# A change to a kernel

A Trainium2 kernel in raw Bass. Each change is traced through the code before it is run; then its result is given, and at the end why.

## The inputs

From the reference program:

~~~python
D_MODEL = 1024
BATCH = 1
SEQ = 512
DEPTH = 2
DEC_BATCH = 8
DEC_SEQ = 8
PAST_LEN = 4096
PAGE_SIZE = 128
EXPAND = 2
D_MIX = EXPAND * D_MODEL
D_SSD = D_MIX // 2
D_RET = D_MIX // 4
D_POOL = D_MIX // 4
SSD_HEAD_DIM = 64
SSD_HEADS = D_SSD // SSD_HEAD_DIM
SSD_GROUPS = 2
SSD_HPG = SSD_HEADS // SSD_GROUPS
SSD_STATE = 128
CONV_WIDTH = 4
CONV_DIM = D_SSD + 2 * SSD_GROUPS * SSD_STATE
SSD_CHUNK = 128
RET_HEADS = 8
RET_HEAD_DIM = D_RET // RET_HEADS
RET_CHUNK = 128
ROPE_BASE = 10000.0
POOL_WINDOWS = (2, 4, 8, 16)
POOL_GROUPS = len(POOL_WINDOWS)
POOL_GROUP_DIM = D_POOL // POOL_GROUPS
POOL_BUF = max(POOL_WINDOWS) - 1
EPS = 1e-6
IN_SIZES = (D_SSD, CONV_DIM, SSD_HEADS, D_RET, D_RET, D_RET, D_RET, D_POOL, D_POOL)
D_IN_PROJ = sum(IN_SIZES)
kernel_name = "hymba_style_ssd_retention_pool_decoder_step"
_drawn_inputs = setup_inputs
def setup_inputs(seed: int = 0) -> dict:
    key = jax.random.key(seed)
    ks = jax.random.split(key, 20)
    f32 = jnp.float32
    nrm = lambda k, s: jax.random.normal(k, s, f32)
    x_prompt = nrm(ks[0], (BATCH, SEQ, D_MODEL))
    x_sample = nrm(ks[1], (DEC_BATCH, DEC_SEQ, D_MODEL))
    state_ssm = 0.1 * nrm(ks[2], (DEPTH, DEC_BATCH, SSD_HEADS, SSD_HEAD_DIM, SSD_STATE))
    state_conv = nrm(ks[3], (DEPTH, DEC_BATCH, CONV_WIDTH - 1, CONV_DIM))
    state_ret = 0.1 * nrm(ks[4], (DEPTH, DEC_BATCH, RET_HEADS, RET_HEAD_DIM, RET_HEAD_DIM))
    state_pool = nrm(ks[5], (DEPTH, DEC_BATCH, POOL_BUF, D_POOL))
    norm_w = 1.0 + 0.02 * nrm(ks[6], (DEPTH, D_MODEL))
    w_in = nrm(ks[7], (DEPTH, D_MODEL, D_IN_PROJ)) * D_MODEL ** -0.5
    conv_w = nrm(ks[8], (DEPTH, CONV_WIDTH, CONV_DIM)) * CONV_WIDTH ** -0.5
    conv_b = 0.02 * nrm(ks[9], (DEPTH, CONV_DIM))
    dt0 = jnp.exp(jax.random.uniform(ks[10], (DEPTH, SSD_HEADS), f32, math.log(1e-3), math.log(1e-1)))
    dt_bias = dt0 + jnp.log(-jnp.expm1(-dt0))
    a_log = jnp.log(jax.random.uniform(ks[11], (DEPTH, SSD_HEADS), f32, 1.0, 16.0))
    d_skip = 1.0 + 0.1 * nrm(ks[12], (DEPTH, SSD_HEADS))
    ssd_norm_w = 1.0 + 0.02 * nrm(ks[13], (DEPTH, D_SSD))
    ret_norm_w = 1.0 + 0.02 * nrm(ks[14], (DEPTH, D_RET))
    pool_w = nrm(ks[15], (DEPTH, POOL_GROUPS, POOL_GROUP_DIM, POOL_GROUP_DIM)) * POOL_GROUP_DIM ** -0.5
    pool_scale = 1.0 + 0.1 * nrm(ks[16], (DEPTH, D_POOL))
    w_out = nrm(ks[17], (DEPTH, D_MIX, D_MODEL)) * D_MIX ** -0.5
    final_norm_w = 1.0 + 0.02 * nrm(ks[18], (D_MODEL,))
    return {"x_prompt": x_prompt, "x_sample": x_sample,
            "state_ssm": state_ssm, "state_conv": state_conv, "state_ret": state_ret, "state_pool": state_pool,
            "norm_w": norm_w, "w_in": w_in, "conv_w": conv_w, "conv_b": conv_b,
            "dt_bias": dt_bias, "a_log": a_log, "d_skip": d_skip,
            "ssd_norm_w": ssd_norm_w, "ret_norm_w": ret_norm_w,
            "pool_w": pool_w, "pool_scale": pool_scale, "w_out": w_out, "final_norm_w": final_norm_w}
def setup_inputs(seed=0):
    import zlib
    import numpy as np
    out = dict(_drawn_inputs(seed))
    spreads = {}
    factors = {'ssd_norm_w': 3.532, 'ret_norm_w': 22.563, 'final_norm_w': 8.461, 'pool_scale': 5.128}
    for name, (base, spread) in spreads.items():
        noise = np.random.default_rng([zlib.crc32(name.encode()), seed]).standard_normal(out[name].shape)
        drawn = base * np.exp(spread * noise) if base else spread * noise
        out[name] = __import__('jax').numpy.asarray(drawn.astype(out[name].dtype))
    for name, factor in factors.items():
        out[name] = (out[name] * factor).astype(out[name].dtype)
    return out
~~~

## The kernel

This version passes the check below. Parts that the changes do not touch are left out, as marked.

~~~python
from contextlib import ExitStack
import numpy as np
import concourse.bass as bass
from concourse import mybir
F32 = mybir.dt.float32
F32R = mybir.dt.float32r
ALU = mybir.AluOpType
ACT = mybir.ActivationFunctionType
P = 128
DEPTH = 2
D_MODEL = 1024
SEQ = 512
NB, NT = 8, 8
SMP = NB * NT
TOK = SEQ + SMP
HALF = TOK // 2
KT = D_MODEL // P
HEADS = 16
HD = 64
PAIRS = HEADS // 2
GROUPS = 2
CH = 128
TILES = SEQ // CH + 1
RH = 8
RP = RH // 2
CW = 4
CONV_CHUNKS = 12
WINDOWS = (2, 4, 8, 16)
PB = 15
PAST = 4096
EPS = 1e-6
U_V = 0
U_Q = U_V + RP
U_K = U_Q + RP
U_CONV = U_K + RP
U_POOL = U_CONV + CONV_CHUNKS
U_GRET = U_POOL + 4
U_GPOOL = U_GRET + RP
U_Z = U_GPOOL + 4
U_OUT = U_Z + PAIRS
LAG = 4
# ... lines 42 to 48 stand in the diff
Y_AT = {0: (0, 1, 2), 1: (3, 4, 5), 2: (6, 7)}
RAW = 2
STRIPS = 4
def seq_of(q, i):
    return 4 * (i % 2) + 2 * (i // 2) + q
RET_SEQ_OF = [n // 2 + NB // 2 * (n % 2) for n in range(NB)]
SEQ_OF = [seq_of(q, i) for q in range(2) for i in range(STRIPS)]
S_STK = U_CONV - 1
S_RET = U_CONV
S_RST = S_RET + 2 * TILES
S_SSD = S_RST + NB // 2
S_SST = S_SSD + 2 * TILES
S_GATE = S_SST + NB // 2
S_RN = S_GATE - 1
S_PL = S_RN + 1
S_RL = S_GATE + 2
S_NORM = U_OUT
POOL_SLOTS = (U_POOL, U_POOL + 1, S_SSD + 2, S_SSD + 4)
assert S_SST == U_GPOOL + 4 and S_RL + 1 < U_OUT and S_SST >= U_Z and S_GATE + PAIRS // 2 <= U_OUT
HALO = 3 + SEQ + NB * (3 + NT)
CVO = HALO - 3
PHALO = PB + SEQ + NB * (PB + NT)
V_NW, V_CW, V_CB = 0, 8, 8 + 48
V_DS = V_CB + 12
V_SN = V_DS + 8
V_RN = V_SN + 8
# ... lines 75 to 77 left out
    at, n = {}, 0
# ... lines 79 to 82 left out
        at[name] = (n, w)
# ... lines 84 to 88 left out
        self.eng, self.chain, self.of, self.n, self.last = eng, chain, of, 0, None
    def go(self, ins, signal=None, n=None, layer=None):
        if signal is None:
            self.n += 1
            signal, n = self.chain, self.n
        else:
            signal, n = self.of(signal, n, layer)
        ins.then_inc(signal, 1)
        self.last = (signal, n)
# ... lines 98 to 105 left out
def trunk(nc: bass.Bass, a):
    with ExitStack() as ctx:
# ... lines 108 to 119 left out
        def sem(name, per_layer=0):
            s = ctx.enter_context(nc.semaphore(name))
            each[s.num] = per_layer
            return s
        def counted(now):
            def of(signal, n, layer=None):
                return signal, n + each[signal.num] * (now() if layer is None else layer)
            return of
        hin = place("hin", [P, 2, KT, TOK], F32R)
        w_raw = place("w_raw", [P, RAW, KT, P])
# ... lines 130 to 157 left out
        tmp = place("tmp", [P, 2, TOK])
        two_at = top[0]
        ssq = place("ssq", [P, TOK])
# ... lines 161 to 184 left out
        ret_sq = (tmp[:, 0, :], tmp[:, 1, :], xbc[:, 8, :], xbc[:, 9, :])
        rstds = (rstd[:, :], ssq[:, :])
# ... lines 187 to 198 left out
        kwm = [place("k_to_end_seq_0", [P, RP * P], at=masked)[0:SMP, :],
               place("k_to_end_seq_1", [P, RP * P], at=rw + 4 * 3072)[0:SMP, :],
               stk[0:SMP, 0:RP * P], ssq[0:SMP, 0:RP * P]]
        ones_ = place("ones", [P, P])
        ones = ones_[:, :]
        acc = ctx.enter_context(nc.psum_tensor("acc", [P, 2, 2, 512], F32))
        mb = ctx.enter_context(nc.psum_tensor("misc", [P, 4, 512], F32))
# ... lines 206 to 209 left out
        def acc_of(unit):
            return acc[:, unit % 2, :, 0:HALF]
        def halves(ap):
            return ap.rearrange("p (a n) -> p a n", a=2)
        def cols(t):
            return slice(t * CH, t * CH + (CH if t < TILES - 1 else SMP))
        def rows(t):
            return CH if t < TILES - 1 else SMP
        def cols_twice(t):
            return slice(t * CH, (t + 1) * CH)
        def strip(i):
            return slice(32 * i, 32 * (i + 1))
        tab_in = sem("tables_loaded")
        dt_in = sem("w_dt_loaded", 16)
        dt_w_ok = sem("w_dt_weighted", 1)
        dt_sum = sem("dt_parts_summed", 1)
        dt_part_ok = sem("dt_parts_read", 1)
        dt_fold = sem("dt_folded", 1)
        dt_ok = sem("dt_scaled", 1)
        vec_in = sem("layer_vectors_loaded", 16)
        s_x = [sem(f"x_loaded_{i}") for i in range(4)]
        s_raw = [sem(f"w_loaded_{i}") for i in range(RAW)]
        s_par = sem("params_loaded", 48)
        s_st = sem("small_states_loaded", 32)
        w0_in = sem("first_w_part_loaded")
        w0_hi = sem("first_w_part_high")
        w0_lo = sem("first_w_part_split")
        w_hid = sem("w_high", UNITS)
        w_split = sem("w_split", UNITS)
        proj = sem("projected", UNITS)
# ... lines 240 to 246 stand in the diff
        p_lo = sem("raw_h_split", KT)
        h_full = sem("h_scaled", KT)
        h_hi = sem("h_high", KT)
        h_lo = sem("h_split", KT)
        dt_s1 = sem("dt_exp", 1)
        dt_s2 = sem("dt_one_plus", 1)
        dt_s3 = sem("dt_log", 1)
        cum_ok = sem("cum_ready", 1)
        wl_ok = sem("exp_to_end", 1)
        stk_ok = sem("stacked_ready", 1)
        stk_T = sem("stacked_turned", 1)
        tokv_ok = sem("token_vecs_ready", 1)
        cum_out = sem("cum_stored", 32)
        cum_in = [sem(f"cum_spread_{i}", 16 * ((TILES + 1 - i) // 2)) for i in range(2)]
        ecs_in = sem("cum_rows_spread", 32)
        ecs_ok = sem("exp_cum_rows", 1)
        halo_in = sem("halo_filled", 16)
        halo_used = sem("halo_used", 16)
        xbc_ok = sem("xbc_ready", CONV_CHUNKS)
        rot = sem("rotated", 2 * RP)
        sT = sem("ssd_turned", TILES)
        s_xdt = sem("ssd_xdt", TILES)
        s_bt = sem("ssd_b_tok", TILES)
        s_exp = sem("ssd_exps", TILES)
        s_row = sem("ssd_row_exps", TILES - 1)
        s_ec = sem("ssd_c_decayed", TILES - 2)
# ... lines 273 to 345 left out
        def _(sp):
            l = 0
            of = counted(lambda: l)
            def load(unit):
                sp.dma_start(w_raw[:, unit % RAW, :, :], a["w"][unit]).then_inc(s_raw[unit % RAW], 16)
# ... lines 351 to 364 left out
            def beside(l, s):
# ... lines 366 to 387 left out
                if s == S_RST - 1:
                    sp.wait_ge(*of(r_s, TILES - 1))
                    for e in range(2):
                        r = slice(e * HD, (e + 1) * HD)
# ... lines 392 to 405 left out
                    if t == TILES - 2:
                        sp.wait_ge(*of(s_h, TILES - 1))
                        sp.dma_start(a["ssm_p"][l], hT[:, :]).then_inc(hp_out, 16)
                        sp.wait_ge(*of(s_Y, TILES - 1))
                        load_four(l, 0)
                    if t == TILES - 1:
                        sp.wait_ge(*of(s_Y, TILES))
                        sp.wait_ge(*of(hp_out, 16))
                        load_four(l, 1)
                if s == S_SST + 3:
                    for q in range(2):
                        sp.wait_ge(*of(hs_n, 2 * q + 2))
                        for n in range(STRIPS * q, STRIPS * (q + 1)):
                            sp.dma_start(a["ssm_s"][l, SEQ_OF[n]], h0[n][:, :]).then_inc(h0_out[n], 16)
                if s == S_GATE:
                    for i in range(NB):
                        sp.wait_ge(*of(h0_out[i], 16))
                    sp.sem_inc(ssd_free, 1)
                if s == S_RL:
                    sp.wait_ge(*of(mix_lo, 8))
                    if l:
                        for i in range(4):
                            sp.wait_ge(*of(x_out[i], 16, l - 1))
                    for i in range(4):
                        sp.dma_start(x[:, 2 * i:2 * i + 2, :], a["x" if l == 0 else "x_kept"][:, 2 * i:2 * i + 2, :])\
                          .then_inc(x_back[i], 16)
# ... lines 432 to 444 stand in the diff
            for l in range(DEPTH):
                if l:
                    sp.wait_ge(*of(y_lo, KT, l - 1))
                    sp.wait_ge(*of(pool_mm, 4, l - 1))
                sp.dma_start(hvec[:, :], a["hvec"][l]).then_inc(s_par, 16)
                sp.dma_start(reset, a["reset"]).then_inc(s_par, 16)
                sp.dma_start(pw[:, :, :], a["pw"][l]).then_inc(s_par, 16)
                for u in range(UNITS):
                    unit = whole(l, u)
                    if unit >= RAW:
                        sp.wait_ge(*of(w_split, unit - RAW + 1, 0))
                        load(unit)
                    if unit == RAW + 1:
                        sp.dma_start(tab[:, :], a["tab"]).then_inc(tab_in, 16)
                    if u >= 4:
                        beside(l, u - 4)
                    if l + 1 < DEPTH and u == U_OUT + 10:
                        sp.wait_ge(*of(y_full, KT))
                        sp.dma_start(vec[:, :], a["vec"][l + 1]).then_inc(vec_in, 16)
                        sp.dma_start(wdt_all[:, :], a["wdt"][l + 1]).then_inc(dt_in, 16)
                    if l + 1 < DEPTH and u in (UNITS - 4, UNITS - 2):
                        keep((u - UNITS + 4) // 2)
                    if l and u in (0, 2):
                        keep(2 + u // 2)
            for half in range(2):
                c = slice(half * HALF, (half + 1) * HALF)
# ... lines 471 to 475 left out
        def _(pe):
# ... lines 477 to 484 left out
            def products(u, half, k):
                unit = whole(l, u)
                out = acc_of(unit)[:, half, :]
                hi, lo = operands(u, k, slice(half * HALF, (half + 1) * HALF))
# ... lines 489 to 492 left out
            def dt_parts(first, end):
                for half in range(2):
                    for k in range(first, end):
                        if half == 0 and l:
                            pe.wait_ge(*of(x_new, OUT_CHUNKS + k + 1, l - 1))
                        elif half == 0 and k % 2 == 0:
                            pe.wait_ge(*of(s_x[k // 2], 16))
                        r = strip(k % 4)
                        mm = pe.matmul(mb[r, half, 0:HALF], wdt[:, k, :], halves(x[:, k, :])[:, half, :],
# ... lines 502 to 504 left out
            def dt_folded():
                pe.wait_ge(*of(dt_part_ok, 1))
                for half in range(2):
                    mm = pe.matmul(mb[0:HEADS, half, 0:HALF], fold, halves(cvt[:, 0, 0:TOK])[:, half, :],
                                   start=True, stop=True)
                mm.then_inc(dt_fold, 1)
            def project_first():
                pe.wait_ge(*of(dt_w_ok, 1))
                dt_parts(0, 2)
                for step in range(KT + LAG):
# ... lines 515 to 519 left out
                    for u, k in ((1, step - LAG), (0, step)):
# ... lines 521 to 526 left out
                        elif k == (0 if u else KT // 2):
# ... lines 528 to 541 left out
                    pe.wait_ge(*of(p_lo, k + 1))
                    for half in range(2):
                        mm = products(0, half, k)
                mm.then_inc(proj, 1)
            def project(u, between=None, at=KT - 1, then=None, then_at=KT):
                pe.wait_ge(*of(w_split, u + 1))
                o = u - U_OUT
                if u == 1:
                    pe.wait_ge(*of(x_new, 2 * OUT_CHUNKS, l - 1))
                elif o < 2:
                    pe.wait_ge(*of(evac, u - 1))
                else:
                    pe.wait_ge(*of(x_new, o - 1))
                for half in range(2):
                    for k in range(KT):
                        if half == 0 and u == EARLY:
                            pe.wait_ge(*of(h_lo, k + 1))
                        if half == 0 and o == 0:
                            pe.wait_ge(*of(mix_lo, k + 1))
                        if half == 0 and o == OUT_CHUNKS:
                            pe.wait_ge(*of(y_lo, k + 1))
                        mm = products(u, half, k)
                        if half * KT + k == at and between is not None:
                            between()
                        if half * KT + k == then_at and then is not None:
                            then()
# ... lines 568 to 573 stand in the diff
                pe.wait_ge(*of(sqd, KT, at))
                for half in range(2):
                    mm = pe.matmul(mb[:, 2 + half, 0:HALF], ones, halves(last)[:, half, :], start=False, stop=True)
                mm.then_inc(nsum, 1)
            def ssd_turn(t):
                n = rows(t)
                if t == 0:
                    pe.wait_ge(*of(xbc_ok, CONV_CHUNKS))
                    pe.wait_ge(*of(rs_n, 2))
                else:
                    pe.wait_ge(*of(s_h, t))
                    pe.wait_ge(*of(s_y, t))
                for j in range(PAIRS):
                    pe.transpose(mb[:, j // 4, (j % 4) * P:(j % 4 + 1) * P], xbc_two[:, j, cols_twice(t)], ident)
                for g in range(GROUPS):
                    pe.matmul(mb[0:n, 2, g * P:g * P + n], xbc[:, 8 + g, cols(t)], xbc[:, 10 + g, cols(t)],
                              start=True, stop=True)
                for g in range(GROUPS):
                    mm = pe.transpose(mb[:, 3, g * P:(g + 1) * P], xbc_two[:, 8 + g, cols_twice(t)], ident)
                mm.then_inc(sT, 1)
            def ssd_y(t):
                n = rows(t)
                pe.wait_ge(*of(s_xdt, t + 1))
                pe.wait_ge(*of(s_bt, t + 1))
                if t < TILES - 1:
                    for g in range(GROUPS):
# ... lines 600 to 605 left out
                for j in range(PAIRS):
# ... lines 607 to 610 left out
                    for e in range(2):
                        h = 2 * j + e
                        r = slice(e * HD, (e + 1) * HD)
# ... lines 614 to 647 left out
            def ret_turn(t):
# ... lines 649 to 656 left out
                for j in range(RP):
                    for e in range(2):
                        r = slice(e * HD, (e + 1) * HD)
# ... lines 660 to 666 left out
            def ret_y(t):
# ... lines 668 to 671 left out
                for j in range(RP):
                    dst = mb[:, 0, j * P:j * P + n]
                    halves_of = [(slice(e * HD, (e + 1) * HD), slice(j * P + e * HD, j * P + (e + 1) * HD))
# ... lines 675 to 683 left out
                if t < TILES - 1:
                    for j in range(RP):
                        for e in range(2):
                            r = slice(e * HD, (e + 1) * HD)
                            c = slice(j * P + e * HD, j * P + (e + 1) * HD)
                            mm = pe.matmul(mb[r, 1, j * HD:(j + 1) * HD], kw[:, c], vtok[:, c], start=True, stop=True)
                    mm.then_inc(r_S, 1)
            def ret_inter(part):
                pe.wait_ge(*of(r0_in, 16))
                for n in range(STRIPS * part, STRIPS * (part + 1)):
                    b = RET_SEQ_OF[n]
                    for j in range(RP):
                        for e in range(2):
                            r = slice(e * HD, (e + 1) * HD)
# ... lines 698 to 702 left out
            def ret_sums(q):
# ... lines 704 to 709 left out
                for j in range(RP):
                    for e in range(2):
                        r = slice(e * HD, (e + 1) * HD)
                        c = slice(j * P + e * HD, j * P + (e + 1) * HD)
# ... lines 714 to 717 left out
            def ret_norm_sum(i):
# ... lines 719 to 723 left out
                for half in range(2):
                    mm = pe.matmul(mb[:, 2 * (i % 2) + half, 0:HALF], blk, halves(ret_sq[i])[:, half, :],
                                   start=True, stop=True)
                mm.then_inc(b_sum, 1)
            def ssd_norm_sum(g):
                pe.wait_ge(*of(b_lo, g + 1))
                pe.wait_ge(*of(b_ln, RP))
                for half in range(2):
                    out = mb[:, 2 * g + half, 0:HALF]
                    pe.matmul(out, ones_r[:, :], halves(sq_hi[g])[:, half, :], start=True, stop=False)
                    mm = pe.matmul(out, ones_r[:, :], halves(sq_lo[g])[:, half, :], start=False, stop=True)
                mm.then_inc(b_sum, 1)
            def pool_mm_(g):
# ... lines 737 to 739 left out
                for half in range(2):
                    mm = pe.matmul(dst[:, half, :], pw[:, g, :], halves(vT[:, g, :])[:, half, :],
                                   start=True, stop=True)
                mm.then_inc(pool_mm, 1)
            def project_last():
# ... lines 745 to 750 left out
                def sum_of(half):
                    out = mb[:, 2 + half, 0:HALF]
                    pe.wait_ge(add_half, half + 1)
                    pe.matmul(out, ones, halves(ssq[:, :])[:, half, :], start=True, stop=False)
                    pe.wait_ge(sq_half, 2 * half + 2)
                    pe.matmul(out, ones, halves(tmp[:, (KT - 1) % 2, :])[:, half, :], start=False,
# ... lines 757 to 768 left out
            for i in range(WARM):
                pe.matmul(mb[:, i % 2, 0:P], ones, ones, start=True, stop=True)
            for l in range(DEPTH):
                if l == 0:
                    project_first()
                else:
                    project_again()
                for u in range(1, UNITS if l + 1 < DEPTH else UNITS - 2):
                    if U_GPOOL + 2 <= u < U_GPOOL + 6:
                        pe.wait_ge(*of(pool_out, u - U_GPOOL - 1))
                    if u == S_RST:
                        project(u, lambda: ret_inter(0), 2, lambda: ret_inter(1), KT + 1)
                    elif S_RST < u <= S_RST + 2:
                        project(u, lambda: ret_sums(u - S_RST - 1))
                    elif u == S_SST:
                        def beside():
                            pool_mm_(3)
                            ssd_inter(0)
                        project(u, beside)
                    elif u == S_SST + 1:
                        project(u, lambda: ssd_inter(1))
                        ssd_inter_turn()
                    elif u == S_SST + 2:
                        project(u, lambda: ssd_sums(0, 0))
                    elif u == S_SST + 3:
                        project(u, lambda: ssd_sums(0, 1), 2)
                        ssd_sums(1, 0)
# ... lines 796 to 802 stand in the diff
                        project(u, lambda: pool_mm_(u - U_GPOOL - 1))
                    elif u > 1 or l:
                        project(u)
                    if u == 2:
                        dt_folded()
                    if U_GPOOL < u < U_GPOOL + 4 and (u - S_SSD) % 2 == 1:
                        pool_mm_(u - U_GPOOL - 1)
                    if u == S_STK:
                        pe.wait_ge(*of(tab_in, 16))
                        pe.wait_ge(*of(stk_ok, 1))
                        for t in range(TILES):
                            mm = pe.transpose(mb[:, t // 4, (t % 4) * 96:(t % 4 + 1) * 96], stk[:, cols(t)] if t < TILES - 1 else gm[0:96, 0, :],
                                              ident[0:96, 0:96])
                        mm.then_inc(stk_T, 1)
                    if S_RET <= u < S_RST:
                        t = (u - S_RET) // 2
                        (ret_turn if (u - S_RET) % 2 == 0 else ret_y)(t)
                    if S_SSD <= u < S_SST:
                        t = (u - S_SSD) // 2
                        (ssd_turn if (u - S_SSD) % 2 == 0 else ssd_y)(t)
                    if u == S_RN + 1:
                        ret_norm_sum(0)
                        ret_norm_sum(1)
            project_last()
        @block.scalar
        def _(eng):
# ... lines 829 to 832 left out
            def high(unit):
# ... lines 834 to 836 left out
                go(act(w_hi[:, unit % 2, :, :], w_raw[:, unit % RAW, :, :], ACT.Copy), w_hid, unit + 1, 0)
# ... lines 838 to 846 left out
            def square(j, at):
                go(act(tmp[:, j % 2, :], x[:, j, :], ACT.Square), sqd, j + 1, at)
            def rs(src, n):
                go(act(halves(rstd[:, :]), src, ACT.Ln, scale=1.0 / n, bias=eps[:, 0:1]))
                settle()
                return act(rstd[:, :], rstd[:, :], ACT.Exp, scale=-0.5)
            def norm_rstd(at):
                eng.wait_ge(*of(nsum, 1, at))
                go(rs(mb[:, 2:4, 0:HALF], D_MODEL), n_rstd, 1, at)
            def read_out(u):
                src = acc_of(whole(l, u))
                if u < U_CONV:
# ... lines 859 to 862 left out
                    go(act(halves(qk[:, i, :]), src, ACT.Copy, scale=1.0 if i < RP else HD ** -0.5), evac, u + 1)
                elif u < U_GRET:
# ... lines 865 to 868 left out
                    go(act(hb[:, w:w + HALF], src[:, 0, :], ACT.Copy))
                    go(act(hb[:, w + HALF:w + SEQ], src[:, 1, 0:SEQ - HALF], ACT.Copy))
                    go(act(hb[:, w + SEQ:].rearrange("p (b n) -> p b n", b=NB)[:, :, w:],
                           src[:, 1, SEQ - HALF:].rearrange("p (b n) -> p b n", b=NB), ACT.Copy), evac, u + 1)
                elif u < U_GPOOL:
                    go(act(halves(qk[:, RP + u - U_GRET, :]), src, ACT.Silu), evac, u + 1)
                elif u < U_Z:
# ... lines 876 to 878 left out
                    go(act(halves(tmp[:, i % 2, :]), src, ACT.Silu), evac, u + 1)
                else:
# ... lines 881 to 885 left out
                    go(act(halves(z_gate[i % 4]), src, ACT.Silu), evac, u + 1)
# ... lines 887 to 904 left out
                n = rows(t)
                if t == 0:
                    eng.wait_ge(*of(cum_in[0], 16))
                    eng.wait_ge(*of(tokv_ok, 1))
                settle()
                for h in range(HEADS * part // parts, HEADS * (part + 1) // parts):
                    m = decay[0:n, t % 2, h, 0:n]
                    go(act(m, m, ACT.Relu, scale=-1.0, bias=tokv[0:n, t, h:h + 1]))
            def ssd_decay(t):
                n = rows(t)
                m = decay[0:n, t % 2, :, 0:n]
                settle()
                go(act(m, m, ACT.Exp, scale=-1.0), s_exp, t + 1)
            def two_rstd(i, n):
                for q in range(2):
                    eng.wait_ge(*of(b_sum, i + q + 1))
                    if i + q >= 2:
                        eng.wait_ge(*of(b_used, i + q - 1))
                    go(act(halves(rstds[q]), mb[:, 2 * q:2 * q + 2, 0:HALF], ACT.Ln, scale=1.0 / n, bias=eps[:, 0:1]),
                       b_ln, i + q + 1)
                settle()
                for q in range(2):
                    go(act(rstds[q], rstds[q], ACT.Exp, scale=-0.5), b_rstd, i + q + 1)
            def ret_slot(t):
                n = rows(t)
                eng.wait_ge(*of(rT, t + 1))
# ... lines 931 to 936 stand in the diff
            for j in range(KT):
# ... lines 938 to 944 stand in the diff
                    high(1)
                if j % 2 == 0:
                    eng.wait_ge(*of(s_x[j // 2], 16))
                raw_high(j, 0)
            for j in range(KT):
                if j >= 2:
                    eng.wait_ge(*of(sq_add, j - 1))
                square(j, 0)
            for l in range(DEPTH):
                for u in range(UNITS if l + 1 < DEPTH else UNITS - 2):
                    if u == S_SST + 1:
                        eng.wait_ge(*of(hs_I, 2))
                        go(act(itok[:, :], mb[:, 2:4, :].rearrange("p a n -> p (a n)"), ACT.Copy), hs_E, 1)
                    m = u - U_OUT - OUT_CHUNKS
                    ahead = l == DEPTH - 1 and u == UNITS - 3
                    if ahead:
                        high(whole(l, u) + 2)
                    if m >= 0:
                        eng.wait_ge(*of(x_new, OUT_CHUNKS + m + 1))
                        if l + 1 < DEPTH:
                            if m == 0:
                                eng.wait_ge(*of(vec_in, 16, l + 1))
                            raw_high(m, l + 1)
                        if m >= 2:
                            eng.wait_ge(*of(sq_add, m - 1, l + 1))
                        square(m, l + 1)
# ... lines 971 to 979 left out
                    if u == 0:
                        eng.wait_ge(*of(dt_sum, 1))
                        go(act(halves(cvt[:, 0, 0:TOK]), mb[:, 0:2, 0:HALF], ACT.Copy), dt_part_ok, 1)
# ... lines 983 to 1047 left out
                    if S_NORM <= u < S_NORM + GROUPS:
                        g = u - S_NORM
                        for j in range(4 * g, 4 * g + 4):
# ... lines 1051 to 1055 left out
                            go(act(tmp[:, j % 2, :], xbc[:, j, :], ACT.Square), b_sq, RP + j + 1)
# ... lines 1057 to 1063 left out
            def square_half(m, half):
                eng.wait_ge(x_half, 2 * half + m - (KT - 2) + 1)
                go(act(halves(tmp[:, m % 2, :])[:, half, :], halves(x[:, m, :])[:, half, :], ACT.Square),
                   sq_half, 2 * half + m - (KT - 2) + 1)
                settle()
                go(act(halves(x[:, m, :])[:, half, :], halves(x[:, m, :])[:, half, :], ACT.Copy,
                       scale=T("fnw")[:, m:m + 1]), x_weighted, 2 * half + m - (KT - 2) + 1)
            def rstd_of(half):
                r = halves(rstd[:, :])[:, half, :]
                eng.wait_ge(sum_half, half + 1)
                go(act(r, mb[:, 2 + half, 0:HALF], ACT.Ln, scale=1.0 / D_MODEL, bias=eps[:, 0:1]))
                settle()
                go(act(r, r, ACT.Exp, scale=-0.5), rstd_half, half + 1)
            settle()
            eng.wait_ge(*of(sq_add, KT - 2, DEPTH))
            square_half(KT - 2, 0)
            square_half(KT - 1, 0)
            rstd_of(0)
            square_half(KT - 2, 1)
            square_half(KT - 1, 1)
            rstd_of(1)
        @block.vector
        def _(eng):
            l = 0
            lane = Lane(eng, chain_v, counted(lambda: l))
            go, settle, of = lane.go, lane.settle, lane.of
            V = nc.vector
            def split(unit):
                eng.wait_ge(*of(w_hid, unit + 1, 0))
                go(V.tensor_tensor(w_lo[:, unit % 2, :, :], w_raw[:, unit % RAW, :, :],
                                   w_hi[:, unit % 2, :, :].bitcast(F32), ALU.subtract), w_split, unit + 1, 0)
            def raw_low(j, at):
                eng.wait_ge(*of(p_hi, j + 1, at))
                go(V.scalar_tensor_tensor(out=raw_h(1, j), in0=x[:, j, :], scalar=v_(V_NW + j),
                                          in1=raw_h(0, j).bitcast(F32), op0=ALU.mult, op1=ALU.subtract), p_lo, j + 1, at)
            def add_square(j, at):
                eng.wait_ge(*of(sqd, j + 1, at))
                settle()
                if j == 0:
                    go(V.tensor_copy(ssq[:, :], tmp[:, j % 2, :]), sq_add, j + 1, at)
                else:
                    go(V.tensor_tensor(ssq[:, :], ssq[:, :], tmp[:, j % 2, :], ALU.add), sq_add, j + 1, at)
            def read_early(u):
                eng.wait_ge(*of(proj, u + 1))
                eng.wait_ge(*of(n_rstd, 1))
                settle()
                src = acc_of(whole(l, u))
                dst = vT[:, u - U_V, :] if u < U_Q else qk[:, u - U_Q, :]
                go(V.tensor_tensor(halves(dst), src, halves(rstd[:, :]), ALU.mult), evac, u + 1)
            def dt_scaled():
                eng.wait_ge(*of(dt_fold, 1))
                eng.wait_ge(*of(n_rstd, 1))
                settle()
                go(V.tensor_tensor(halves(dt_raw), mb[0:HEADS, 0:2, 0:HALF], halves(rstd[0:HEADS, :]), ALU.mult),
                   dt_ok, 1)
            def dt_weights(at):
                eng.wait_ge(*of(dt_in, 16, at))
                eng.wait_ge(*of(vec_in, 16, at))
                go(V.tensor_tensor(wdt[:, :, :], wdt[:, :, :], v_(V_NW, KT).unsqueeze(2).to_broadcast([P, KT, DT_W]),
                                   ALU.mult), dt_w_ok, 1, at)
            def scaled(first, end):
                eng.wait_ge(*of(dt_sum, 1))
                for j in range(first, end + 1):
                    if j < end:
                        if l and j % 2 == 0:
                            eng.wait_ge(*of(x_out[j // 2], 16, l - 1))
                        go(V.scalar_tensor_tensor(out=x[:, j, :], in0=x[:, j, :], scalar=v_(V_NW + j),
                                                  in1=rstd[:, :], op0=ALU.mult, op1=ALU.mult), h_full, j + 1)
                    if j > first:
# ... lines 1133 to 1137 left out
            def dt_part(k):
                if k == 0:
                    eng.wait_ge(*of(dt_s1, 1))
                    go(V.tensor_scalar(dt_u, dt_e, 1.0, None, ALU.add), dt_s2, 1)
# ... lines 1142 to 1144 left out
                elif k == 2:
# ... lines 1146 to 1149 left out
                    go(V.scalar_tensor_tensor(out=dt_r, in0=dt_raw, scalar=0.0, in1=dt_r, op0=ALU.max, op1=ALU.add))
                elif k == 3:
# ... lines 1152 to 1154 left out
                    go(V.tensor_tensor_scan(cum, reset, dt_v, 0.0, ALU.mult, ALU.add))
                elif k == 4:
# ... lines 1157 to 1165 left out
                elif k == 6:
# ... lines 1167 to 1170 left out
            def conv(i):
# ... lines 1172 to 1180 left out
                for c in (2, 1, 0):
                    settle()
                    ins = V.scalar_tensor_tensor(out=o, in0=h[:, c:c + CVO], scalar=w[c], in1=o, op0=ALU.mult,
                                                 op1=ALU.add)
# ... lines 1185 to 1188 left out
            def rotate(i):
# ... lines 1190 to 1197 left out
                go(V.tensor_tensor(q, q, cvt[:, 1, 0:TOK], ALU.add), rot, i + 1)
# ... lines 1199 to 1249 left out
            def ssd_2(t):
                n = rows(t)
                if t < TILES - 1:
# ... lines 1253 to 1258 left out
                    else:
# ... lines 1260 to 1264 left out
                        go(V.tensor_tensor(hT[:, :], hT[:, :], st, ALU.add), s_h, t + 1)
                    settle()
                eng.wait_ge(*of(s_Y, t + 1))
                for j in range(PAIRS):
# ... lines 1269 to 1273 left out
                    ins = V.scalar_tensor_tensor(out=y, in0=y, scalar=v_(V_DS + j), in1=src, op0=ALU.mult,
                                                 op1=ALU.add)
# ... lines 1276 to 1285 left out
            def ssd_decayed(first, end):
                eng.wait_ge(*of(hs_I, first // STRIPS + 1))
                eng.wait_ge(*of(s_row, TILES - 1))
                settle()
                for n in range(first, end):
# ... lines 1291 to 1293 left out
            def ssd_add(q, g):
                eng.wait_ge(*of(hs_S, 2 * q + g + 1))
                settle()
                c = slice(g * 512, (g + 1) * 512)
                for i in range(STRIPS):
                    h = h0[STRIPS * q + i]
                    ins = V.tensor_tensor(h[:, c], h[:, c], mb[:, i, :], ALU.add)
# ... lines 1301 to 1304 left out
            def ssd_sample_y():
# ... lines 1306 to 1308 left out
                for i in range(2):
                    at = slice(i * HD, (i + 1) * HD)
# ... lines 1311 to 1315 left out
                go(V.tensor_tensor(xbc[:, 0:8, SEQ:], xbc[:, 0:8, SEQ:], ecs[:, :, :], ALU.add), hs_y, 1)
# ... lines 1317 to 1347 left out
            def diag(ap, e):
                r = slice(e * HD, (e + 1) * HD)
                return ap[r, :, e * HD:(e + 1) * HD]
            def ret_2(t):
# ... lines 1352 to 1356 left out
                if t < TILES - 1:
# ... lines 1358 to 1363 left out
                    else:
                        for e in range(2):
                            r = slice(e * HD, (e + 1) * HD)
# ... lines 1367 to 1369 left out
                        go(V.tensor_tensor(diag(rS, 0), diag(rS, 0), sm[0], ALU.add))
                        go(V.tensor_tensor(diag(rS, 1), diag(rS, 1), sm[1], ALU.add), r_s, t + 1)
# ... lines 1372 to 1375 left out
            def ret_sample_y():
                eng.wait_ge(*of(rs_I, 1))
                settle()
                for e in range(2):
                    r = slice(e * HD, (e + 1) * HD)
                    ins = V.tensor_tensor(qk[r, 0:RP, SEQ:], qk[r, 0:RP, SEQ:],
                                          mb[r, 3 - e, 0:RP * SMP].rearrange("p (j n) -> p j n", j=RP), ALU.add)
# ... lines 1383 to 1391 left out
            def ret_add(q):
# ... lines 1393 to 1395 left out
                go(V.tensor_tensor(st, st, mb[:, :, 0:RP * HD], ALU.add), rs_n, q + 1)
            def pool(i):
# ... lines 1398 to 1401 left out
                while w < WINDOWS[i]:
                    dst = bufs[0]
                    settle()
                    go(V.tensor_tensor(dst[:, 2 * w - 1:PHALO], cur[:, 2 * w - 1:PHALO], cur[:, w - 1:PHALO - w],
                                       ALU.add))
# ... lines 1407 to 1421 left out
            def pool_gate(i):
                eng.wait_ge(*of(pool_mm, i + 1))
                settle()
                go(V.scalar_tensor_tensor(out=halves(vT[:, i, :]), in0=acc_of(whole(l, U_GPOOL + i)), scalar=v_(V_PS + i),
                                          in1=halves(tmp[:, i % 2, :]), op0=ALU.mult, op1=ALU.mult),
                   pool_out, i + 1)
            def ret_out(i):
                q = qk[:, i, :]
                eng.wait_ge(*of(b_rstd, i + 1))
                settle()
                go(V.scalar_tensor_tensor(out=q, in0=q, scalar=v_(V_RN + i), in1=rstds[i % 2], op0=ALU.mult,
                                          op1=ALU.mult), b_used, i + 1)
                settle()
                go(V.tensor_tensor(q, q, qk[:, RP + i, :], ALU.mult), ret_full, i + 1)
            def mix_low(which, i):
                go(V.tensor_tensor(mix[:, which, 1, i, :], (vT, qk)[which][:, i, :],
                                   mix[:, which, 0, i, :].bitcast(F32), ALU.subtract), mix_lo, 4 * which + i + 1)
            def z_use(i):
                eng.wait_ge(*of(evac, U_Z + i + 1))
                settle()
                go(V.tensor_tensor(xbc[:, i, :], xbc[:, i, :], z_gate[i % 4], ALU.mult), g_z_used, i + 1)
            go(V.memset(pad[:, :], 0.0))
            go(V.memset(stk[:, :], 0.0))
            go(V.memset(ones, 1.0))
            V.memset(eps[:, :], EPS).then_inc(eps_ok, 1)
            settle()
            dt_weights(0)
            for j in range(KT):
                if j == 1:
# ... lines 1451 to 1457 stand in the diff
                if j == 4:
                    split(1)
                raw_low(j, 0)
            for j in range(KT - 1):
                add_square(j, 0)
            for l in range(DEPTH):
                for u in range(UNITS if l + 1 < DEPTH else UNITS - 2):
                    before(u)
                    even = S_SSD <= u < S_SST and (u - S_SSD) % 2 == 0
                    if even:
                        ssd_1((u - S_SSD) // 2)
                    o = u - U_OUT
                    ahead = o < OUT_CHUNKS or l == DEPTH - 1 and u == UNITS - 3
                    if ahead and whole(l, u) + 2 < DEPTH * UNITS:
                        split(whole(l, u) + 2)
                    if o >= 0:
                        m = o % OUT_CHUNKS
                        eng.wait_ge(*of(proj, u + 1))
                        if o < OUT_CHUNKS and o % 2 == 0:
                            eng.wait_ge(*of(x_back[o // 2], 16))
                        settle()
                        go(V.tensor_tensor(halves(x[:, m, :]), halves(x[:, m, :]), acc_of(whole(l, u)), ALU.add),
                           x_new, o + 1)
# ... lines 1481 to 1487 stand in the diff
                    if u == UNITS - 4 and l + 1 < DEPTH:
                        dt_weights(l + 1)
                    if u < EARLY:
                        read_early(u)
                        if u < KT // 2:
                            settle()
                            scaled(2 * u, 2 * u + 2)
                    if l == 0 and u == U_Q:
                        eng.wait_ge(*of(tab_in, 16))
                    if U_Q <= u < U_CONV:
                        rotate(u - U_Q)
                    if u == 2:
                        dt_scaled()
                    if DT_AT <= u < DT_AT + 8:
                        settle()
                        dt_part(u - DT_AT)
                    if u == S_STK:
                        eng.wait_ge(*of(stk_T, 1))
                        settle()
                        go(V.tensor_copy(tokv[:, 0:4, :], mb[:, 0, 0:384].rearrange("p (t n) -> p t n", t=4)))
                        go(V.tensor_copy(tokv[:, 4, :], mb[:, 1, 0:96]), tokv_ok, 1)
                    if S_RET <= u < S_RST:
                        t = (u - S_RET) // 2
                        (ret_1 if (u - S_RET) % 2 == 0 else ret_2)(t)
                    if u == S_RST - 1:
                        ret_k_seq()
# ... lines 1514 to 1547 left out
                    if S_NORM <= u < S_NORM + GROUPS:
                        g = u - S_NORM
                        for j in range(4 * g, 4 * g + 4):
                            eng.wait_ge(*of(b_sq, RP + j + 1))
                            settle()
                            if j % 4 == 0:
                                go(V.tensor_copy(z_gate[g], tmp[:, j % 2, :]), b_add, j + 1)
                            else:
                                go(V.tensor_tensor(z_gate[g], z_gate[g], tmp[:, j % 2, :], ALU.add), b_add, j + 1)
                        if g == 0:
                            go(V.tensor_copy(ones_r[:, :], ones))
# ... lines 1559 to 1570 left out
            def x_of(m, half):
                n = 2 * half + m - (KT - 2) + 1
                xh = halves(x[:, m, :])[:, half, :]
                eng.wait_ge(p_half, n)
                settle()
                go(V.tensor_tensor(xh, xh, acc_of(whole(DEPTH - 1, UNITS - KT + m))[:, half, :], ALU.add), x_half, n)
            def square_of(half):
                s_h = halves(ssq[:, :])[:, half, :]
                eng.wait_ge(sq_half, 2 * half + 1)
                settle()
                go(V.tensor_tensor(s_h, s_h, halves(tmp[:, KT % 2, :])[:, half, :], ALU.add), add_half, half + 1)
            def out_of(first, end, half):
# ... lines 1583 to 1585 left out
                r = halves(rstd[:, :])[:, half, :].unsqueeze(1).to_broadcast([P, 2, HALF])
                for i in range(first, end):
                    two = x[:, 2 * i:2 * i + 2, half * HALF:(half + 1) * HALF]
# ... lines 1589 to 1678 left out
    half = HD // 2
# ... lines 1680 to 1779 left out
~~~

## The check

Each version is built for the chip and then run in the instruction-level simulator with its race detector on. The run must end, and the outputs must be finite and agree with the reference within bounds. A version can fail by a data race, a semaphore race, a deadlock, NaN or inf, wrong values, a read of memory that it has not written, or a refusal by the build. The simulator fills memory that was never written with NaN and refuses most reads of bytes that still belong to an earlier tile. The race detector takes semaphore waits and drains, with what follows from them, as order. Queue order serves between TensorE's matmuls and transposes, except in the row-tile case below; on another engine it does not order a compute instruction's write after an earlier compute instruction's read, whatever the distance. It also counts as data races, when nothing orders them, two engines on one PSUM bank and 32-partition quadrant, reads included; two matmuls from different row tiles of one tiling mode into one bank and quadrant; and two Pool instructions in which different Q7 cores both read or both write the same 16 partitions, the cores being counted from each operand's start partition. A wait on an engine's compute instruction covers its earlier compute instructions. Most reads of SBUF or PSUM bytes last written under another tensor's name are refused, padding included.

## Change 1, to the kernel above

~~~diff
--- before.py
+++ after.py
@@ -42,7 +42,7 @@
 EARLY = 5
 DT_AT = 3
 DT_W = 32
-WARM = 16
+WARM = 11
 OUT_CHUNKS = D_MODEL // P
 UNITS = U_OUT + 2 * OUT_CHUNKS
 CONV_ORDER = (8, 9, 10, 11, 0, 1, 2, 3, 4, 5, 6, 7)
@@ -240,7 +240,7 @@
         evac = sem("acc_read", U_OUT)
         x_new = sem("x_updated", 2 * OUT_CHUNKS)
         sqd = sem("squared", KT)
-        sq_add = sem("squares_added", KT - 1)
+        sq_add = sem("squares_added", KT)
         nsum = sem("norm_sum", 1)
         n_rstd = sem("norm_rstd", 1)
         p_hi = sem("raw_h_high", KT)
@@ -432,13 +432,12 @@
             def keep(i):
                 sp.wait_ge(*of(x_new, OUT_CHUNKS + 2 * i + 2, 0))
                 sp.dma_start(a["x_kept"][:, 2 * i:2 * i + 2, :], x[:, 2 * i:2 * i + 2, :]).then_inc(x_out[i], 16)
+            first, rest = slice(0, KT // 2), slice(KT // 2, KT)
             sp.dma_start(vec[:, :], a["vec"][0]).then_inc(vec_in, 16)
+            sp.dma_start(w_raw[:, 0, first, :], a["w"][0][:, first, :]).then_inc(w0_in, 16)
             sp.dma_start(wdt_all[:, :], a["wdt"][0]).then_inc(dt_in, 16)
-            first, rest = slice(0, KT // 2), slice(KT // 2, KT)
-            for i in range(4):
+            for i in range(1, 4):
                 sp.dma_start(x[:, 2 * i:2 * i + 2, :], a["x"][:, 2 * i:2 * i + 2, :]).then_inc(s_x[i], 16)
-                if i == 0:
-                    sp.dma_start(w_raw[:, 0, first, :], a["w"][0][:, first, :]).then_inc(w0_in, 16)
                 if i == 1:
                     sp.dma_start(w_raw[:, 0, rest, :], a["w"][0][:, rest, :]).then_inc(s_raw[0], 16)
                     load(1)
@@ -568,6 +567,13 @@
                 mm.then_inc(proj, 1)
             def norm_sum(at):
                 last = tmp[:, (KT - 1) % 2, :]
+                if at:
+                    pe.wait_ge(*of(sq_add, KT, at))
+                    for half in range(2):
+                        mm = pe.matmul(mb[:, 2 + half, 0:HALF], ones, halves(ssq[:, :])[:, half, :],
+                                       start=True, stop=True)
+                    mm.then_inc(nsum, 1)
+                    return
                 pe.wait_ge(*of(sq_add, KT - 1, at))
                 for half in range(2):
                     pe.matmul(mb[:, 2 + half, 0:HALF], ones, halves(ssq[:, :])[:, half, :], start=True, stop=False)
@@ -796,7 +802,7 @@
                     elif u == S_SST + 4:
                         project(u, lambda: ssd_sums(1, 1), KT)
                     elif u == S_NORM + 3:
-                        project(u, lambda: (ssd_norm_sum(0), ssd_norm_sum(1)), 2)
+                        project(u, lambda: (ssd_norm_sum(0), ssd_norm_sum(1)), 4)
                     elif u == S_RN + 2:
                         project(u, lambda: (ret_norm_sum(2), ret_norm_sum(3)), KT + KT // 2)
                     elif U_GPOOL < u < U_GPOOL + 4 and (u - S_SSD) % 2 == 0:
@@ -931,6 +937,7 @@
                 if t > 0:
                     eng.wait_ge(*of(r_S, t))
                 go(act(vtok[0:n, :], mb[0:n, 3, :], ACT.Copy), r_v, t + 1)
+            eng.dma_start(x[:, 0:2, :], a["x"][:, 0:2, :]).then_inc(s_x[0], 16)
             eng.preload_act_table_set("natural_log_exp_and_others")
             eng.wait_ge(*of(eps_ok, 1))
             eng.wait_ge(*of(vec_in, 16))
@@ -938,7 +945,7 @@
                 if j == 1:
                     eng.wait_ge(w0_in, 16)
                     go(act(w_hi[:, 0, 0:KT // 2, :], w_raw[:, 0, 0:KT // 2, :], ACT.Copy), w0_hi, 1)
-                if j == 2:
+                if j == 4:
                     eng.wait_ge(*of(s_raw[0], 16))
                     go(act(w_hi[:, 0, KT // 2:KT, :], w_raw[:, 0, KT // 2:KT, :], ACT.Copy), w_hid, 1, 0)
                 if j == 4:
@@ -1451,7 +1458,7 @@
                     eng.wait_ge(w0_hi, 1)
                     go(V.tensor_tensor(w_lo[:, 0, 0:KT // 2, :], w_raw[:, 0, 0:KT // 2, :],
                                        w_hi[:, 0, 0:KT // 2, :].bitcast(F32), ALU.subtract), w0_lo, 1)
-                if j == 2:
+                if j == 4:
                     eng.wait_ge(*of(w_hid, 1, 0))
                     go(V.tensor_tensor(w_lo[:, 0, KT // 2:KT, :], w_raw[:, 0, KT // 2:KT, :],
                                        w_hi[:, 0, KT // 2:KT, :].bitcast(F32), ALU.subtract), w_split, 1, 0)
@@ -1481,7 +1488,7 @@
                         if o >= OUT_CHUNKS:
                             if l + 1 < DEPTH:
                                 raw_low(m, l + 1)
-                            if m < KT - 1:
+                            if m < KT - 1 or l + 1 < DEPTH:
                                 add_square(m, l + 1)
                             if not ahead and whole(l, u) + 2 < DEPTH * UNITS:
                                 split(whole(l, u) + 2)
~~~

### Trace

1. The hunks, in the diff's order.
 - `WARM` 16 to 11: fewer warm-up matmuls into `mb` banks 0 and 1.
 - `sq_add = sem("squares_added", KT)`: the per-layer stride of one semaphore goes from 7 to 8.
 - SP prologue: the load of `x[:, 0:2, :]` leaves SP, and the first half of `w_raw` slot 0 is issued before `wdt_all`.
 - `norm_sum(at)`: a new branch for nonzero `at`, reading all of `ssq` and writing `mb` banks 2 and 3.
 - `ssd_norm_sum` is called after product 4 instead of product 2 of unit `S_NORM + 3`.
 - ACT issues the DMA of `x[:, 0:2, :]` with `s_x[0]`.
 - ACT and Vector prologues: the second half of the weight split moves from j = 2 to j = 4.
 - Vector tail of the layer: `add_square(m, l + 1)` also runs at m = 7 when `l + 1 < DEPTH`.

2. Warm-up. The loop `for i in range(WARM)` writes `mb[:, i % 2, 0:P]`, still with both values of `i % 2`. All are on TensorE, with `start=True, stop=True`. The printed PE code increments nothing there, so no count depends on 11 or 16. Closed.

3. Moved x load. Can `s_x[0]` still reach 16? ACT issues one DMA with `.then_inc(s_x[0], 16)`, and SP's loop is now `range(1, 4)`, so each of the four semaphores gets exactly one DMA. The readers are ACT's `eng.wait_ge(*of(s_x[j // 2], 16))` and the PE's `pe.wait_ge(*of(s_x[k // 2], 16))`. The DMA is issued before any ACT wait in the prologue, so nothing blocks it. A plain DMA from ACT is allowed: the Trainium skill's DMA page gives SP and ACT as HWDGE issuers. Vector reads x in `raw_low` after `p_hi`, which ACT signals after its own wait. Closed.

4. SP reorder. `w0_in` still has one DMA and ACT waits `w0_in` 16 at j = 1. `first, rest` is now assigned before its first use. `wdt_all` signals `dt_in`, on which `dt_weights` waits. Closed.

5. Weight split at j = 4. Can the prologue lock up? ACT at j = 4 waits `s_raw[0]`, copies the half and signals `w_hid` 1, then calls `high(1)`, which gives `w_hid` 2. Vector at j = 4 waits `w_hid` 1, emits `w_split` 1, then `split(1)` waits `w_hid` 2 and emits `w_split` 2. The order agrees on both engines. No ACT or Vector step printed in these loops waits on a PE product. The exact waits in `project_first` are partly left out, but `elif k == (0 if u else KT // 2)` places the full-weight wait at k = 4 for unit 0 and k = 0 for unit 1. `p_lo` 1 to 4 come from Vector before j = 4, and `p_lo` 5 after it. No cycle appears.

6. `ssd_norm_sum` placement. With `at=4`, the call follows product `half * KT + k == 4`, in half 0. Its waits `b_lo` and `b_ln` were already due in this same unit two products earlier, and the unit's `proj` increment comes later in either case. The writes to `mb` banks 0 to 3 only move later within the unit. No new wait arises.

7. The `sq_add` stride. `counted` returns `n + each[signal.num] * layer`, and `go` always does `ins.then_inc(signal, 1)`. So the targets assume each lower layer index produced exactly 8 increments. How many does index 0 produce? The Vector prologue reads `for j in range(KT - 1): add_square(j, 0)`, which is j = 0..6, so 7 increments. The diff leaves this loop alone. In the old code a stride of 7 matched those 7 increments exactly, so no unseen eighth increment can have existed there.

8. Index 1, run by hand from value 7. At l = 0, m runs 0..7 with the new condition true, so eight increments take the value from 7 to 15. ACT's `square(m, 1)` waits `of(sq_add, m - 1, l + 1)`: for m = 2 the target is 1 + 8 = 9, which Vector reaches after `add_square(1, 1)`, and that needs only `square(1, 1)`. For m = 7 the target is 6 + 8 = 14, reached after m = 6. These waits ask for one addition more than before but are satisfied, since the square needed was issued earlier on ACT.

9. Does Vector block itself on the shifted target? After `add_square(0, 1)` the lane's `last` is `(sq_add, 9)` while the value is 8. For l = 0 and o >= 8, `ahead` is false and `whole(l, u) + 2 < DEPTH * UNITS` holds. So `split(...)` follows at once, and its own `go` replaces `last` with `w_split`. `split` itself contains no `settle()`, so Vector need not stop here. The body of `settle` is left out, but the stop below does not depend on it.

10. `norm_sum(1)`. The new branch does `pe.wait_ge(*of(sq_add, KT, at))`, with target 8 + 8 = 16. The value after all of l = 0 is 15. The next increment can only be `add_square(0, 2)`, at the output units of l = 1, u = U_OUT + 8. Vector's `read_early(u)` in l = 1 first needs `n_rstd` of that layer, which ACT's `norm_rstd` gives after `nsum`, which the PE gives only after this wait. That is a cycle. The call site of `norm_sum` is left out, but `n_rstd` needs `nsum` for index 1 and `norm_sum` is the printed source of it.

11. An independent count from printed lines only. ACT's tail waits `eng.wait_ge(*of(sq_add, KT - 2, DEPTH))`, which is 6 + 16 = 22. The increments are 7 (index 0), 8 (index 1) and 6 (index 2, since l = 1 stops at `UNITS - 2`, m = 0..5). The total is 21. The wait could never be met even if the first one were passed. Under the old stride the same sum was 6 + 14 = 20 against 7 + 7 + 6 = 20.

12. Anything earlier, such as a race? `norm_sum(1)` would read `ssq` after Vector's last addition, and the shifted ACT waits are stricter, so `tmp` reuse is ordered at least as well as before. `sq_add` is incremented only by Vector, in order, so no wait can be met by different increments. The values of index 0 stay right: `norm_sum(0)` waits 7, and 7 increments exist.

13. Weighing. The reordered loads and the later weight split close. The stride of 8 against a first round of 7 increments leaves `sq_add` one short for ever, on every schedule. The PE should stop at 16 with the semaphore at 15 as layer 1 begins, and ACT and Vector behind it. The forecast is a deadlock.

Verdict before the run: it deadlocks (chance of passing: 2 in 100).

### Result

The version deadlocked.

~~~text
DeadlockException: Deadlock detected!
simulate(): machine quiescent with 44 timeline(s) still parked — deadlock:
  core 0 I-10442: parked on SemWait { wait: SyncWait { sync_type: semaphore, id: 119, ant_name: Some("w_high"), wait_mode: sem_ge_imm, wait_value: Some(63), wait_reg: None }, receive_overhead_ns: 7 }
  core 0 I-11577: parked on SemWait { wait: SyncWait { sync_type: semaphore, id: 121, ant_name: Some("projected"), wait_mode: sem_ge_imm, wait_value: Some(65), wait_reg: None }, receive_overhead_ns: 35 }
  core 0 I-331: parked on SemWait { wait: SyncWait { sync_type: semaphore, id: 120, ant_name: Some("w_split"), wait_mode: sem_ge_imm, wait_value: Some(63), wait_reg: None }, receive_overhead_ns: 0 }
  core 0 I-4325: parked on SemWait { wait: SyncWait { sync_type: semaphore, id: 125, ant_name: Some("squares_added"), wait_mode: sem_ge_imm, wait_value: Some(16), wait_reg: None }, receive_overhead_ns: 29 }
[cut]
~~~

## Trying a fix

Steps 7 and 10 found this: the PE's wait on "squares_added" for 16 is `norm_sum(1)`, 8 + 8, against 7 + 8 = 15 increments. The waits on "projected" 65, "w_high" 63 and "w_split" 63 belong to the stalled rest; the message is cut. The first round must supply an eighth addition, which `norm_sum(0)` then reads from `ssq`.

~~~diff
--- before.py
+++ after.py
@@ -567,18 +567,8 @@
                 mm.then_inc(proj, 1)
             def norm_sum(at):
-                last = tmp[:, (KT - 1) % 2, :]
-                if at:
-                    pe.wait_ge(*of(sq_add, KT, at))
-                    for half in range(2):
-                        mm = pe.matmul(mb[:, 2 + half, 0:HALF], ones, halves(ssq[:, :])[:, half, :],
-                                       start=True, stop=True)
-                    mm.then_inc(nsum, 1)
-                    return
-                pe.wait_ge(*of(sq_add, KT - 1, at))
+                pe.wait_ge(*of(sq_add, KT, at))
                 for half in range(2):
-                    pe.matmul(mb[:, 2 + half, 0:HALF], ones, halves(ssq[:, :])[:, half, :], start=True, stop=False)
-                pe.wait_ge(*of(sqd, KT, at))
-                for half in range(2):
-                    mm = pe.matmul(mb[:, 2 + half, 0:HALF], ones, halves(last)[:, half, :], start=False, stop=True)
+                    mm = pe.matmul(mb[:, 2 + half, 0:HALF], ones, halves(ssq[:, :])[:, half, :],
+                                   start=True, stop=True)
                 mm.then_inc(nsum, 1)
             def ssd_turn(t):
@@ -1466,5 +1456,5 @@
                     split(1)
                 raw_low(j, 0)
-            for j in range(KT - 1):
+            for j in range(KT):
                 add_square(j, 0)
             for l in range(DEPTH):
~~~

The rounds now give 8, 8 and 6 increments, so the targets 8, 16 and 22 are all met. The eighth addition needs only `sqd` 8, for which ACT needs `sq_add` 6, so no cycle arises. The PE reads `ssq` after that addition, and `nsum` follows the last read of `tmp`, which keeps later reuse ordered. A race in a left-out line that the deadlock hid remains possible, but a pass is likely. Chance of passing: 90 in 100.

The patched version passed the check.

The run confirms counts that close on the simulator's schedule; the patched version was not run on a chip. This cures the fault. It gives up round 0's overlap, where the PE could sum `ssq` before the last square was ready. "The first round must supply an eighth addition" is too strong: with `sem("squares_added", KT - 1)`, later rounds' eighth addition could signal a semaphore of its own. The two hunks were tested only together.

## Why change 1 failed

`counted` returns `n + each[signal.num] * layer`, so a stride holds only if every earlier round makes exactly that many increments. Before the change each full round, the prologue's included, stopped at `KT - 1` additions, which matched the stride, and the PE folded in the last square itself. A chip would hang as well: the increments still to come stand behind the wait, and the Trainium skill's page on debugging hangs names unsatisfiable semaphore waits as a cause.

The trace in hindsight. The forecast was right. Step 10 decided it, on the counts of steps 7 and 8. Step 10 rested on the unprinted call site of `norm_sum`, which the parked wait settles; step 9 rested on the unprinted body of `settle`, which the verdict did not need. Step 5 leaned on partly omitted waits in `project_first`; the run reached layer 1's norm, so the prologue did not lock.

Step 11's second shortfall, 22 against 7 + 8 + 6 = 21, recounts correctly but was never reached in the failing run. The patched version does not have it: 6 + 16 = 22 against 8 + 8 + 6 = 22.

To carry over. When a change alters the per-layer stride of a counted semaphore, or the number of increments that a round makes, count the increments of every round, the prologue's round 0 included, and compare the running total with each later wait's target.
